# A change to a kernel

A Trainium2 kernel in Tile. Each change is traced through the code before it is run; then its result is given, and at the end why.

## The inputs

From the reference program:

~~~python
D_MODEL = 1024
BATCH = 1
SEQ = 512
DEPTH = 1
CHUNK = 64
HEAD_DIM = 64
H_SB = 8
H_CH = 8
W_SB = H_SB * HEAD_DIM
W_CH = H_CH * HEAD_DIM
MIX_WIDTH = W_SB + W_CH
LOOKBACK = 8
BAND = (LOOKBACK + 1) * CHUNK
REL_CLIP = 128
Q_BLOCK = 128
D_FF = 2816
PLE_DIM = 256
EPS = 1e-6
NEG_INF = -1e30
kernel_name = "hybrid_stickbreak_chunkattn_macaron_block"
_drawn_inputs = setup_inputs
def setup_inputs(seed: int = 0) -> dict:
    key = jax.random.key(seed)
    ks = jax.random.split(key, 24)
    f32 = jnp.float32
    def w(k, shape, fan_in):
        return jax.random.normal(k, shape, f32) * (fan_in ** -0.5)
    def gain(k, n):
        return 1.0 + 0.05 * jax.random.normal(k, (DEPTH, n), f32)
    return {
        "x": jax.random.normal(ks[0], (BATCH, SEQ, D_MODEL), f32),
        "p": jax.random.normal(ks[1], (DEPTH, BATCH, SEQ, PLE_DIM), f32),
        "g_ffn1_pre": gain(ks[2], D_MODEL),
        "g_ffn1_post": gain(ks[3], D_MODEL),
        "w_ffn1_gate": w(ks[4], (DEPTH, D_MODEL, D_FF), D_MODEL),
        "w_ffn1_up": w(ks[5], (DEPTH, D_MODEL, D_FF), D_MODEL),
        "w_ffn1_down": w(ks[6], (DEPTH, D_FF, D_MODEL), D_FF),
        "g_mix_pre": gain(ks[7], D_MODEL),
        "g_mix_post": gain(ks[8], D_MODEL),
        "w_in": w(ks[9], (DEPTH, D_MODEL, 3 * MIX_WIDTH), D_MODEL),
        "g_out_sb": gain(ks[10], W_SB),
        "g_out_ch": gain(ks[11], W_CH),
        "rel_bias": 0.02 * jax.random.normal(ks[12], (DEPTH, H_CH, 2 * REL_CLIP + 1), f32),
        "w_out": w(ks[13], (DEPTH, MIX_WIDTH, D_MODEL), MIX_WIDTH),
        "g_ffn2_pre": gain(ks[14], D_MODEL),
        "g_ffn2_post": gain(ks[15], D_MODEL),
        "w_ffn2_gate": w(ks[16], (DEPTH, D_MODEL, D_FF), D_MODEL),
        "w_ffn2_up": w(ks[17], (DEPTH, D_MODEL, D_FF), D_MODEL),
        "w_ffn2_down": w(ks[18], (DEPTH, D_FF, D_MODEL), D_FF),
        "w_ple_proj": w(ks[19], (DEPTH, PLE_DIM, D_MODEL), PLE_DIM),
        "w_ple_gate": w(ks[20], (DEPTH, D_MODEL, D_MODEL), D_MODEL),
        "g_ple_post": gain(ks[21], D_MODEL),
    }
def setup_inputs(seed=0):
    import zlib
    import numpy as np
    out = dict(_drawn_inputs(seed))
    spreads = {}
    factors = {'rel_bias': 8.0, 'g_ffn2_pre': 2.837, 'g_ffn2_post': 4.064, 'g_ple_post': 2.999}
    for name, (base, spread) in spreads.items():
        noise = np.random.default_rng([zlib.crc32(name.encode()), seed]).standard_normal(out[name].shape)
        drawn = base * np.exp(spread * noise) if base else spread * noise
        out[name] = __import__('jax').numpy.asarray(drawn.astype(out[name].dtype))
    for name, factor in factors.items():
        out[name] = (out[name] * factor).astype(out[name].dtype)
    return out
~~~

## The kernel

This version passes the check below. Parts that the changes do not touch are left out, as marked.

~~~python
from contextlib import ExitStack, contextmanager
import numpy as np
import concourse.bass as bass
import concourse.tile as tile
from concourse import mybir
from concourse._compat import with_exitstack
F32 = mybir.dt.float32
F32R = mybir.dt.float32r
I32 = mybir.dt.int32
AF = mybir.ActivationFunctionType
ALU = mybir.AluOpType
PSUM = bass.MemoryType.PSUM
P = 128
T = 512
HT = 256
D = 1024
KD = 8
DFF = 2816
KF = 22
EPS = 1e-6
LOOK = 3
RAW = 2
LAG_T = 3
LAG_AV = 5
START = 15
FILL = (2, 4, 3, 4, 3, 3, 2, 2, 4, 3, 2, 2, 3, 3, 2, 3, 4, 3, 2, 0, 4, 3, 2, 2, 2, 3, 4, 3, 4, 3, 3, 2, 3, 2, 1, 3, 3, 4, 4, 3, 2, 4, 2, 3, 3, 2, 4, 2, 3, 3, 1, 1, 1, 4, 3, 1, 3, 0, 0, 1, 0, 1, 1, 0, 1, 0, 0, 0, 0)
G_F1PRE, G_F1POST, G_MPRE, G_MPOST, G_F2PRE, G_F2POST, G_SB, G_CH = 0, 8, 16, 24, 32, 40, 48, 52
HALVES = ((0, HT), (HT, T))
PLAIN = 4
PAIRS = (KF - PLAIN) // 2
GROUPS = ((0, PLAIN), (4, 10), (10, 16), (16, KF))
BUILD = 3
GAPS = (("U0", 0), ("U2", 0), ("U4", 0), ("U3", 0), ("U6", 0), ("U5", 0), ("s0", 2), ("s2", 0), ("U1", 0))
ORDER = (0, 1, 2, 4, 3, 6, 5)
LAST = 6
N1, Q1A, Q1B, NMA, NMB = (1, 25, 35), (13, 20), (8, 21), (34, 51), (68, 81)
QMA, QMB, N2A, N2B, Q2A, Q2B = (7, 13), (14, 21), (45, 73), (74, 77), (14, 21), (9, 14)
NO0, NO1 = (1, 6, 2), (5, 4)
DUP = True
ACT_SCALE = (0, 1)
B_AT, B_FIRST, NEXT_AT = 5, 0, (5, 7, 7, 7)
WARM = 9
TAIL_ROOT = 3
PLAN = (("v", 0, 0), ("v", 0, 1), ("qk", 2), ("qk", 3), ("v", 1, 0), ("qk", 4), ("qk", 5), ("qk", 6), ("v", 1, 1), ("qk", 7))
@with_exitstack
def block_kernel(ctx, tc, xT, pT, gains, ident_d, bias_d, wgu1, wst1, wd1, wdst1, wqk, wv, wo, wgu2, wst2, wd2, wdst2, wpp, wpg, gple, out):
    nc = tc.nc
    pe, act, dve, pool = nc.tensor, nc.scalar, nc.vector, nc.gpsimd
    cp = ctx.enter_context(tc.tile_pool(name="const", bufs=1))
    wp = ctx.enter_context(tc.tile_pool(name="wp", bufs=4))
    up = ctx.enter_context(tc.tile_pool(name="up", bufs=1))
    up.tile([P, 48], F32, name="place", tag="place", bufs=1)
    tp = ctx.enter_context(tc.tile_pool(name="tp", bufs=4))
    pp = ctx.enter_context(tc.tile_pool(name="pp", bufs=2, space=PSUM))
    ctx.enter_context(tc.manual_schedule(engines={mybir.EngineType.PE}))
    h = cp.tile([P, KD, T], F32, name="h")
    ident = cp.tile([P, P], F32, name="ident")
    ones = cp.tile([P, P], F32, name="ones")
    gt = cp.tile([P, 64], F32, name="gt")
    acc = cp.tile([P, T], F32, name="acc")
    Rpre = cp.tile([P, T], F32, name="Rpre")
    eps = cp.tile([P, 1], F32, name="eps")
    Rc, rq = cp.tile([P, 4], F32, name="Rc"), cp.tile([P, 8], F32, name="rq")
    Rq, nRq = rq[:, 0:4], rq[:, 4:8]
    def psum(tag, name, cols=T):
        return pp.tile([P, cols], F32, name=name, tag=tag, bufs=2)
    def tmp(name, tag):
        return tp.tile([P, T], F32, name=name, tag=f"t{tag}", bufs=1)
    def small(name):
        return tp.tile([P, 4], F32, name=name, tag=name.rstrip("01"), bufs=1)
    def gcol(base, k):
        return gt[:, base + k:base + k + 1]
    chunks = []
    def ffn_order():
        items = []
        for p in range(PAIRS):
            items.append((p,))
            for g in range(1, len(GROUPS) - 1):
                if p == (GROUPS[g][1] - PLAIN) // 2:
                    items += [(g, q) for q in range(2)]
        places = {7 * n + 2 * i: ("p", op, item) for n, item in enumerate(items) for i, op in enumerate(ORDER)}
        plain = [("d", 0, m) for m in range(KD)]
        for place, d in zip((-2, -1, 1, 3, 5), plain[3:]):
            places[place] = d
        for n, step in zip((9, 11, 13), (("e", len(GROUPS) - 1, 0), ("e", len(GROUPS) - 1, 1), ("more", 0, 0))):
            places[7 * len(items) - 7 + n] = step
        return [("e", 0, m) for m in range(3)] + [places[i] for i in sorted(places)]
    ffn_steps = ffn_order()
    def ffn_chunks(w_gu, w_st, w_d, w_dst, first=0):
        chunks.extend((w_gu[c], 1024) for c in range(first, 4 + 2 * PLAIN - 4))
        for kind, a, b in ffn_steps:
            if kind == "more":
                continue
            if kind != "p":
                chunks.append((w_d[a, b], (GROUPS[a][1] - GROUPS[a][0]) * P))
            elif len(b) == 1:
                chunks.append((w_st[b[0]], (a, b, 1024)))
            else:
                chunks.append((w_dst[b[0] - 1, b[1]], (a, b, 768)))
        chunks.extend((w_d[len(GROUPS) - 1, m], (GROUPS[-1][1] - GROUPS[-1][0]) * P) for m in range(KD - LAST, KD))
    ffn_chunks(wgu1, wst1, wd1, wdst1)
    mixer_at = len(chunks)
    qk_chunks = [(wqk[g, i, j], 1024) for g in range(2) for i in range(4) for j in range(2)]
    v_chunks = [(wv[g, i, c], 1024) for g in range(2) for i in range(2) for c in range(2)]
    chunks.extend(qk_chunks[:4])
    for kind, *at in PLAN:
        if kind == "qk":
            chunks.extend(qk_chunks[2 * at[0]:2 * at[0] + 2])
        else:
            chunks.extend(v_chunks[4 * at[0] + 2 * at[1]:4 * at[0] + 2 * at[1] + 2])
    out_chunks = [(wo[g, c], 1024) for g in range(2) for c in range(4)]
    lead_chunks = [(wgu2[c], 1024) for c in range(4)]
    chunks.extend(out_chunks[:4 + B_FIRST] + lead_chunks + out_chunks[4 + B_FIRST:])
    lead_at = len(chunks) - 8 + B_FIRST
    ffn_chunks(wgu2, wst2, wd2, wdst2, 4)
    deep = set(range(mixer_at, lead_at + 8 - B_FIRST))
    ple_at = len(chunks)
    chunks.append((pT, 1024))
    chunks.extend((wpp[c], 1024) for c in range(2))
    chunks.extend((wpg[c], 1024) for c in range(8))
    deep.update(range(ple_at, len(chunks)))
    raws, splits, marks = {}, {}, {}
    tp.tile([P, 8], F32, name="pad", tag="pad", bufs=1)
    pos, n_dma, n_split = [0], [0], [0]
    SUMS = {0: ("x", (0, 0), (1, 0)), 1: ("r", (0, 1), None), 2: ("x", None, (1, 1)), 3: ("x", None, (0, 1)),
            4: ("y", (1, 1), (1, 0)), 5: ("x", None, None), 6: ("y", None, None)}
    running = {}
    def emit_dma(cuts=1, queues=(nc.sync,)):
        i = n_dma[0]
        src, n = chunks[i]
        n_dma[0] += 1
        if isinstance(n, tuple):
            op, item, n = n
            kind, block, _ = SUMS[op]
            if block is None:
                return
            r = wp.tile([P, 1024], F32, name=f"w{kind}{i}", tag=f"w{kind}", bufs={"x": 3, "y": 1, "r": RAW}[kind])
            nc.sync.dma_start(out=r[:, :n], in_=src[block[0], block[1]])
            if kind == "r":
                raws[i] = r
            else:
                running[kind, item] = r
            return
        tag = "wx" if i in deep and (i - (ple_at if i >= ple_at else mixer_at)) % 5 < 3 else "wr"
        r = wp.tile([P, 1024], F32, name=f"wr{i}", tag=tag, bufs={"wx": 3, "wr": RAW}[tag])
        for q in range(cuts):
            queues[q % len(queues)].dma_start(out=r[:, q * n // cuts:(q + 1) * n // cuts], in_=src[:, q * n // cuts:(q + 1) * n // cuts])
        raws[i] = r
    apart = {lead_at + j: None for j in range(4)}
    def emit_split(cuts=1, between=None):
        i = n_split[0]
        src, n = chunks[i]
        n_split[0] += 1
        add = None
# ... lines 155 to 160 left out
        if i in apart:
            splits[i] = apart[i]()
            for q, (hi, lo) in enumerate(zip(*splits[i])):
                split_to(hi[:], lo[:], r[:, q * T:(q + 1) * T])
            return
        if i in late:
            hi, lo = late[i]()
        else:
            hi, lo = (wp.tile([P, 1024], F32R, name=f"w{q}{i}", tag=f"w{q}", bufs=4) for q in "hl")
        for q in range(cuts):
            a, b = q * n // cuts, (q + 1) * n // cuts
            with behind("evac"):
                marks["split"] = split_to(hi[:, a:b], lo[:, a:b], r[:, a:b])
            if between is not None and q == 0:
                between()
        splits[i] = (hi, lo)
        if add is not None:
            sum_in(r[:, :n], src[add[0], add[1]])
    def sum_in(r, block):
        pool.dma_start(out=r, in_=block, accum_op=ALU.add)
    late = {}
    def ensure(i):
        i = min(i, len(chunks) - 1)
        while n_split[0] <= i:
            while n_dma[0] < min(n_split[0] + (5 if n_dma[0] in deep else RAW), len(chunks)):
                emit_dma()
            emit_split()
    def get(look=LOOK):
        while pos[0] in apart:
            pos[0] += 1
        i = pos[0]
        pos[0] += 1
        ensure(i + look)
        return splits.pop(i)
    pending = []
    def at(n, fn):
        pending.append([n, fn])
    def mm3(ps, hi, lo, mh, ml, start, stop, skip=False):
        pe.matmul(ps, hi, mh, start=start, stop=False, skip_group_check=skip)
        pe.matmul(ps, hi, ml, start=False, stop=False, skip_group_check=skip)
        pe.matmul(ps, lo, mh, start=False, stop=stop, skip_group_check=skip)
        for item in list(pending):
            item[0] -= 1
            if item[0] == 0:
                pending.remove(item)
                item[1]()
    def chain(name, a, c0, c1, n, R, root=False):
        b0, b1 = c0 // P, c1 // P
        ps = psum("T", f"{name}_ss", 4)
        for b in range(b0, b1):
            pe.matmul(ps[:, b:b + 1], a[:, b * P:(b + 1) * P], ones[:, 0:1], start=True, stop=True)
        rsqrt(ps, b0, b1, n, R, root)
    def rsqrt(ps, b0, b1, n, R, root=False):
# ... lines 214 to 237 left out
    def preload(ins):
        marks["table"] = ins
        with behind("table"):
            act.activation(small("nx")[:, 0:1], eps[:], AF.Sqrt)
    def bcast(name, R, c0, c1, tag="T"):
        ps = psum(tag, f"{name}_rb")
# ... lines 244 to 251 left out
        return ps
    def add_sq(name, src, first, c0, c1):
        if first:
            act.activation(acc[:, c0:c1], src, AF.Square)
        else:
            q = tmp(f"{name}_sq", 2)
            marks["sq"] = (act.activation(q[:, c0:c1], src, AF.Square).ins,
                           dve.tensor_tensor(acc[:, c0:c1], acc[:, c0:c1], q[:, c0:c1], ALU.add).ins)
    def split_to(hi, lo, src, g=None):
        if g is None:
            a = act.copy(hi, src)
            b = dve.tensor_tensor(lo, src, hi.bitcast(F32), ALU.subtract)
        else:
            a = act.activation(hi, src, AF.Copy, scale=g)
            b = dve.scalar_tensor_tensor(lo, src, g, hi.bitcast(F32), ALU.mult, ALU.subtract)
        return a.ins, b.ins
    @contextmanager
    def behind(*names):
        with ExitStack() as stack:
            for name in names:
                for ins in marks.get(name, ()):
                    stack.enter_context(tc.issue_after(ins))
            yield
    def split_h(u, k, c0, c1, gpre):
        return split_to(u[0][:, k, c0:c1], u[1][:, k, c0:c1], h[:, k, c0:c1], None if gpre is None else gcol(gpre, k))
    def squares(name, c0, c1):
        for k in range(KD):
            add_sq(f"{name}_{k}", h[:, k, c0:c1], k == 0, c0, c1)
    def both_squares(name):
        for hf, (c0, c1) in enumerate(HALVES):
            squares(f"{name}{hf}", c0, c1)
    def pre_norm(name, c0, c1, n_sum, n_bcast, root=True, then=None):
        def sums():
            chain(name, acc, c0, c1, D, Rc, root)
        def spread():
            ps = bcast(name, Rc, c0, c1)
            act.copy(Rpre[:, c0:c1], ps[:, c0:c1])
            if then is not None:
                then()
        at(n_sum, sums)
        at(n_bcast, spread)
    def post(name, f, c0, c1, n_sum, n_bcast, gpost, u=None, gpre=None, then=None):
        R = []
        def sums():
            R.append(small("post_R"))
            chain(name, acc, c0, c1, D, R[0], True)
        def spread():
            ps = bcast(name, R[0], c0, c1)
            for k in range(KD):
                t = tmp(f"{name}_t{k}", k % 2)
                dve.scalar_tensor_tensor(t[:, c0:c1], f[:, k, c0:c1], gcol(gpost, k), ps[:, c0:c1], ALU.mult, ALU.mult)
                dve.tensor_tensor(h[:, k, c0:c1], h[:, k, c0:c1], t[:, c0:c1], ALU.add)
                marks[name, k] = split_h(u, k, c0, c1, gpre)
            if then is not None:
                then()
        at(n_sum, sums)
        at(n_bcast, spread)
    def big(name, at, dtype=F32R):
        return up.tile([P, KD, T], dtype, name=name, tag=f"u{at}")
    def new_u(name, a, b):
        return [big(f"{name}_hi", a), big(f"{name}_lo", b)]
# ... lines 313 to 316 left out
        for hf, (c0, c1) in enumerate(halves):
# ... lines 318 to 335 left out
    def ffn(name, u, sp, pl, go, gpre, sa, sb, fa):
        U, W = {}, {}
        def unit(nm, tag, bufs=1, dtype=F32):
            return sp.tile([P, 1024], dtype, name=f"{name}_{nm}", tag=tag, bufs=bufs)
        def half4(t):
            return t.rearrange("p (k c) -> p k c", k=4)
        def two(t):
            return t.rearrange("p (a c) -> p a c", a=2)
        for tag, gap in GAPS:
            if gap:
                sp.tile([P, 8 * gap], F32, name=f"{name}_gap{tag}", tag=f"gap{tag}", bufs=1)
            for q in "hl":
                unit(f"at{tag}{q}", (f"s{q}{tag[1]}" if tag[0] == "s" else f"{tag}{q}"), 1, F32R)
        def block(i, j):
            return W["un"][:, 4 * j:4 * j + 4, HT * i:HT * (i + 1)]
        def normed(i, j):
            if "un" not in W:
                W["un"] = big(f"{name}_un", fa, F32)
            for k in range(4 * j, 4 * j + 4):
                c = slice(HT * i, HT * (i + 1))
                dve.scalar_tensor_tensor(W["un"][:, k, c], h[:, k, c], gcol(gpre, k), Rpre[:, c], ALU.mult, ALU.mult)
        def operand(i, src):
            hi, lo = (half4(unit(f"U{i}{q}", f"U{i}{q}", 1, F32R)) for q in "hl")
            marks["built"] = split_to(hi, lo, src)
            U[i] = hi, lo
        def work(q):
            W[q] = half4(unit(f"w{q}", "b", 3))
            return W[q]
        def s1():
            dve.tensor_tensor(work(1), block(1, 1), block(1, 0), ALU.subtract)
            operand(2, W[1])
        def s2():
            dve.scalar_tensor_tensor(work(2), W[1], -1.0, block(0, 0), ALU.mult, ALU.subtract)
        def s4():
            dve.scalar_tensor_tensor(work(4), W[2], -1.0, block(0, 1), ALU.mult, ALU.subtract)
            operand(4, W[4])
            with behind("built"):
                operand(3, W[2])
        def s3():
            dve.tensor_tensor(work(3), block(0, 0), block(1, 0), ALU.subtract)
            operand(6, W[3])
        s, grp = {}, {}
        def s_tiles(m):
            if m < PLAIN:
                return [two(unit(f"s{q}{m}", f"s{q}{m}", 1, F32R)) for q in "hl"]
            tag = {0: "s{}2", 2: "s{}0", 4: "U1{}"}[m - GROUPS[-1][0]]
            return [two(unit(f"s{q}{m}", tag.format(q), 1, F32R)) for q in "hl"]
        V = {op: {} for op in range(7)}
        def keep_blocks(g, r, bt):
            if r == 0:
                grp[g] = [big(f"{name}_v{q}{g}", at)[:].rearrange("p a c -> p (a c)") for q, at in enumerate((sb, fa))]
                grp[g] += [unit(f"v{tag}{g}", tag, 1, F32R) for tag in ("sh0", "sl0", "sh2")]
            v0, v1, v2, v3, v4 = grp[g]
            def entries(t, c0, n):
                return t[:, c0:c0 + 512 * n].rearrange("p (h o c) -> p h o c", h=2, o=n)
            e2 = entries(v2, 0, 2) if r == 2 else entries(v1, 2048 + 1024 * r, 2)
            e4 = entries(v1, 0, 4) if r == 2 else entries(v0, 2048 * r, 4)
            e1 = entries(v4, 0, 1) if r == 2 else entries(v3, 512 * r, 1)
            b4 = bt.rearrange("p a (t c) -> p (a t) c", t=2)
            split_to(e2[:, 0], e2[:, 1], b4[:, 0::2])
            w = half4(unit(f"vw{g}{r}", "b", 3))
            dve.tensor_tensor(w[:, 0:2], b4[:, 0::3], b4[:, 1:2].broadcast_to([P, 2, HT]), ALU.subtract)
            dve.scalar_tensor_tensor(w[:, 2], w[:, 1], -1.0, b4[:, 0], ALU.mult, ALU.subtract)
            dve.scalar_tensor_tensor(w[:, 3], w[:, 2], -1.0, b4[:, 2], ALU.mult, ALU.subtract)
            split_to(e4[:, 0], e4[:, 1], w)
            split_to(e1[:, 0], e1[:, 1], b4[:, 3:4])
            for e, ops in ((e2, (0, 1)), (e4, (6, 2, 3, 4)), (e1, (5,))):
                for i, op in enumerate(ops):
                    V[op][r] = e[:, 0, i], e[:, 1, i]
        def keep(m, b, c0=0, c1=T, t0=0, t1=2):
            g = next(g for g, (k0, k1) in enumerate(GROUPS) if k0 <= m < k1)
            if 0 < g < len(GROUPS) - 1:
                return keep_blocks(g, (m - GROUPS[g][0]) // 2, b)
            if m not in s:
                hi, lo = s_tiles(m)
                for q in range(2):
                    s[m + q] = hi[:, q, :], lo[:, q, :]
                s[m, m + 1] = hi, lo
            hi, lo = s[m, m + 1]
            return split_to(hi[:, t0:t1, c0:c1], lo[:, t0:t1, c0:c1], b[:, t0:t1, c0:c1])
        plain_b = {}
        def plain(m, pg, pu):
# ... lines 418 to 430 left out
        steps = [lambda: normed(0, 0), lambda: normed(0, 1), lambda: operand(0, block(0, 0)),
                 lambda: operand(1, block(0, 1)), lambda: normed(1, 0), lambda: normed(1, 1), s1, s2, s4, s3,
                 lambda: operand(5, block(1, 1))]
        def build():
            if steps:
                with behind("split", "norm", "plain", "built"):
                    steps.pop(0)()
        def whole():
            for c in range(2):
                plain(c, pl[2 * c], pl[2 * c + 1])
            marks.pop("built", None)
            for _ in range(2):
                build()
# ... lines 444 to 446 left out
        st, waiting, done = {}, [], {0}
        def kept(p, bt):
            m = PLAIN + 2 * p
            if any(k1 <= m for g, (_, k1) in enumerate(GROUPS) if g not in done):
                waiting.append((m, bt))
            else:
                keep(m, bt)
        def banks(op, item):
            d = st.setdefault(item, {})
            if op in (0, 1, 2):
                d["abc"[op]] = psum("ABz"[op], f"{name}_{'abc'[op]}{'_'.join(map(str, item))}")
            return d, d["a"], d["abcacaa"[op]]
        def product(op, item):
            if len(item) == 2:
                return down_product(op, item)
            p, = item
            d, a, ps = banks(op, item)
            while op not in U:
                build()
            hi, lo = get(0)
            uh, ul = U[op]
            for t in range(2):
                for k in range(4):
                    q = slice((4 * t + k) * P, (4 * t + k + 1) * P)
                    mm3(ps[:, t * HT:(t + 1) * HT], hi[:, q], lo[:, q], uh[:, k, :], ul[:, k, :],
                        op < 3 and t == 0 and k == 0, t == 1 and k == 3, skip=True)
            if op == 1:
                g0 = d["g0"] = tmp(f"{name}_g0{p}", p % 2)
                marks["evac"] = (act.copy(g0[:], ps[:]).ins, dve.tensor_tensor(g0[:], a[:], g0[:], ALU.add).ins)
                act.activation(g0[:], g0[:], AF.Silu)
            elif op == 2:
                d["y"] = sp.tile([P, T], F32, name=f"{name}_y{p}", tag="y", bufs=2)
                marks["evac"] = act.copy(d["y"][:], ps[:]).ins,
            elif op == 3:
                x = tmp(f"{name}_x{p}", 3)
                marks["evac"] = (act.copy(x[:], d["c"][:]).ins, dve.tensor_tensor(x[:], a[:], x[:], ALU.add).ins)
                d["bt"] = two(unit(f"b{PLAIN + 2 * p}", "b", 3))
                out(d["bt"][:, :, :HT], x, d["g0"])
                if p == PAIRS - 1:
                    keep(PLAIN + 2 * p, d["bt"], 0, HT)
            elif op == 6:
                marks["evac"] = dve.tensor_tensor(d["y"][:], a[:], d["y"][:], ALU.add).ins,
            elif op == 5:
                g1 = tmp(f"{name}_g1{p}", 2)
                if p < PAIRS - 1:
                    marks["evac"] = act.activation(g1[:], a[:], AF.Silu).ins,
                    out(d["bt"][:, :, HT:], d["y"], g1)
                    kept(p, st.pop(item)["bt"])
                    ensure(pos[0] - 1 + LOOK)
                    return
                for t in range(2):
                    c = slice(t * HT, (t + 1) * HT)
                    act.activation(g1[:, c], a[:, c], AF.Silu)
                    dve.scalar_tensor_tensor(d["bt"][:, t, HT:], d["y"][:, c], -1.0, g1[:, c], ALU.mult, ALU.mult)
                    marks["evac"] = keep(PLAIN + 2 * p, d["bt"], HT, T, t, t + 1)
                preload(marks["evac"])
            ensure(pos[0] - 1 + LOOK)
        SIGNS = {0: (0, 0, ALU.add), 1: (0, 0, ALU.add), 2: (1, 1, ALU.subtract), 3: (0, 1, ALU.subtract),
                 4: (0, 1, ALU.subtract), 6: (1, 1, ALU.subtract), 5: (1, 0, ALU.add)}
        def down_product(op, item):
            g, q = item
            _, _, ps = banks(op, item)
            hi, lo = get(0)
            at_ = [(t, k) for t in range(2) for k in range(2)] + [(t, 2) for t in range(2)]
            for t, k in at_:
                c = slice((3 * t + k) * P, (3 * t + k + 1) * P)
                mm3(ps[:, t * HT:(t + 1) * HT], hi[:, c], lo[:, c], *V[op][k],
                    op < 3 and (t, k) == (0, 0), (t, k) == (1, 2), skip=True)
            i, n, sign = SIGNS[op]
            dst = f[:, 2 * q + 4 * n:2 * q + 4 * n + 2, HT * i:HT * (i + 1)]
            marks["evac"] = dve.tensor_tensor(dst, dst, two(ps), sign).ins,
            if op == ORDER[-1] and q == 1:
                done.add(g)
                for m, bt in waiting:
                    keep(m, bt)
                waiting.clear()
            ensure(pos[0] - 1 + LOOK)
        def out(dst, x, g):
            dve.scalar_tensor_tensor(dst, two(x), -1.0, two(g), ALU.mult, ALU.mult)
        def down(ps, w, g, c0, c1, ks=None, last=True):
            hi, lo = w
            k0, k1 = GROUPS[g]
            for k in ks or range(k0, k1):
                q = slice((k - k0) * P, (k - k0 + 1) * P)
                sh, sl = s[k]
                mm3(ps[:, c0:c1], hi[:, q], lo[:, q], sh[:, c0:c1], sl[:, c0:c1],
                    k == k0, k == k1 - 1, skip=ks is not None)
        def f_out(ps, m, c0, c1):
            dve.tensor_tensor(f[:, m, c0:c1], f[:, m, c0:c1], ps[:, c0:c1], ALU.add)
            add_sq(f"{name}_f{m}_{c0}", f[:, m, c0:c1], m == 0, c0, c1)
        def used(nm, i):
            return lambda: [unit(f"{nm}{q}", f"U{i}{q}", 1, F32R) for q in "hl"]
        base = pos[0] + 2 * (PLAIN - 2)
        with_chunk = [step for step in ffn_steps if step[0] != "more"]
        for n, (kind, x, y) in enumerate(with_chunk):
            if kind == "e" and x and y == 0:
                late[base + n] = used(f"e{y}", y)
        for j, i in enumerate((2, 4, 3, 6, 5, 0)):
            late[base + len(with_chunk) + j] = used(f"last{j}", i)
        for m in range(2, PLAIN):
            pair = []
            for c in range(2):
                hi, lo = get()
                ps = psum("zA"[m % 2], f"{name}_p{m}_{c}")
                for k in range(KD):
                    mm3(ps[:], hi[:, k * P:(k + 1) * P], lo[:, k * P:(k + 1) * P],
                        u[0][:, k, :], u[1][:, k, :], k == 0, k == KD - 1)
                pair.append(ps)
            plain(m, *pair)
        for n in range(len(steps)):
            at(1 + BUILD * n, build)
        f, head = big(f"{name}_f", sa, F32), []
        def begun(w, ps, g, y):
            k0, k1 = GROUPS[g]
            cut = k0 + 2 if g == 0 else k1 - 2
            if g and y:
                down(ps, w, g, 0, T, range(k0, k0 + 2))
                more.append(lambda: down(ps, w, g, 0, T, range(k0 + 2, cut)))
            else:
                down(ps, w, g, 0, T, range(k0, cut))
            return lambda c0=0, c1=T, ks=range(cut, k1): down(ps, w, g, c0, c1, ks)
        more = []
        for kind, x, y in ffn_steps:
            if kind == "p":
                product(x, y)
                continue
            if kind == "more":
                more.pop()()
                continue
            w, ps = get(), psum("BBz"[y] if kind == "e" else "zB"[y % 2], f"{name}_d{x}{y}")
            if kind == "e":
                head.append((ps, begun(w, ps, x, y)))
                if x == 0 and y == 2:
                    for m, (ps, rest) in enumerate(head):
                        rest()
                        act.copy(f[:, m, :], ps[:])
                    head = []
                continue
            down(ps, w, x, 0, T)
            act.copy(f[:, y, :], ps[:])
        for _, rest in head:
            rest(0, HT)
        for k in range(KF - 2, KF):
            for _, rest in head:
                rest(HT, T, (k,))
        for y, (ps, _) in enumerate(head):
            f_out(ps, y, 0, T)
        last = [get() for _ in range(LAST)]
        marks.pop("evac")
        ensure(pos[0] + 3)
        def tail(hf):
            c0, c1 = HALVES[hf]
            for j in range(LAST):
                m = KD - LAST + j
                ps = psum("Az"[(m + hf) % 2], f"{name}_dt{m}_{hf}")
                down(ps, last[j], len(GROUPS) - 1, c0, c1)
                f_out(ps, m, c0, c1)
        tail(0)
        return f, tail
    dve.memset(ones[:], 1.0)
    pool.memset(eps[:], EPS)
    warm = psum("T", "warm", P)
    for _ in range(WARM):
        pe.matmul(warm[:], ones[:], ones[:], start=True, stop=True)
    u = new_u("u1", 0, 1)
    def first_x():
        with behind("split"):
            marks["evac"] = split_h(u, 0, 0, T, G_F1PRE)
    for j in range(4):
        if j == 0:
            nc.sync.dma_start(out=gt[:, :56], in_=gains)
        nc.sync.dma_start(out=h[:, 2 * j, :], in_=xT[2 * j * P:(2 * j + 1) * P, :])
        if j < RAW:
            emit_dma(1 if j else 2, (nc.sync,) if j else (nc.scalar, nc.sync))
# ... lines 621 to 630 left out
        else:
            nc.sync.dma_start(out=ident[:], in_=ident_d)
    for base in (G_F1POST, G_F2POST):
        dve.tensor_scalar(gt[:, base:base + 8], gt[:, base:base + 8], 0.5, None, ALU.mult)
    def begin_f1(done):
        def first_squares():
            with behind("first"):
                squares("n1", 0, T)
        at(N1[0], first_squares)
        pre_norm("n1", 0, T, *N1[1:], root=False, then=done)
    pl, go = ffn_lead("f1", u, [(0, T)], begin_f1)
    with tc.tile_pool(name="s1", bufs=1, reuse_waits="tile") as sp:
        f, tail = ffn("f1", u, sp, pl, go, G_F1PRE, 0, 1, 2)
        um = new_u("um", 1, 2)
        post("q1a", f, 0, HT, *Q1A, G_F1POST, um, G_MPRE)
        tail(1)
    with tc.tile_pool(name="mx", bufs=1, reuse_waits="tile") as mp:
        vt = {}
        qk_w = [get(3 - j) for j in range(4)]
        pq = [psum("Az"[c // 2], f"pj00{c}") for c in range(4)]
        post("q1b", f, HT, T, *Q1B, G_F1POST, um, G_MPRE, then=lambda: both_squares("nm"))
        pre_norm("nma", 0, HT, *NMA)
        pre_norm("nmb", HT, T, *NMB, then=lambda: first_heads())
        for hf, (c0, c1) in enumerate(HALVES):
            order = [(k, c) for k in range(KD) for c in range(4)]
            if hf:
                order[16:] = [(k, c) for c in range(4) for k in range(4, KD)]
            for k, c in order:
                hi, lo = qk_w[c]
                mm3(pq[c][:, c0:c1], hi[:, k * P:(k + 1) * P], lo[:, k * P:(k + 1) * P],
                    um[0][:, k, c0:c1], um[1][:, k, c0:c1], k == 0, k == KD - 1)
        def first_heads():
            dve.tensor_scalar(Rq[:], Rc[:], 0.125, None, ALU.mult)
            dve.tensor_scalar(nRq[:], Rc[:], -0.125, None, ALU.mult)
            with behind("sq"):
                qks[0], qks[1] = qk_out(0, 0, pq[:2]), qk_out(0, 1, pq[2:])
        def qk_out(g, i, pss):
            top, bot = slice(0, 64), slice(64, P)
            def tile_(name):
                return mp.tile([P, T], F32R, name=f"{name}{g}{i}", tag=name, bufs=2)
# ... lines 671 to 708 left out
        def values(g, i, tag):
            t = mp.tile([P, 4, 4, 2, 64], F32R, name=f"v{g}{i}", tag="v", bufs=3)
# ... lines 711 to 726 left out
        def scores(g, hd, qi, qk):
            qd, ql, ks = qk
            r = hd % 2
            w = T - qi * P
            ps = psum("z", f"z{g}{hd}{qi}")
            pe.matmul(ps[:, :w], qd[r][:, qi * P:(qi + 1) * P], ks[r][:, qi * P:], start=True, stop=False)
            pe.matmul(ps[:, :w], ql[r][:, qi * P:(qi + 1) * P], ks[r][:, qi * P:], start=False, stop=True)
            return ps, w
        def a_tile(g, hd, qi):
            return mp.tile([P, T - qi * P], F32, name=f"a{g}{hd}{qi}", tag=f"a{qi}", bufs=2)
        def weights_sb(hd, qi, qk):
            ps, w = scores(0, hd, qi, qk)
            nm = f"{hd}{qi}"
            be = mp.tile([P, T], F32, name=f"be{nm}", tag="be", bufs=2)
            fa = mp.tile([P, T], F32, name=f"fa{nm}", tag="fa", bufs=2)
# ... lines 742 to 752 left out
        def weights_ch(hd, qi, qk):
            if qi == 0:
                bias_t[hd] = mp.tile([P, T], F32, name=f"bi{hd}", tag="fa", bufs=2)
# ... lines 756 to 759 left out
            zb = mp.tile([P, T], F32, name=f"zb{nm}", tag="be", bufs=2)
            a = a_tile(1, hd, qi)
            mx, sm = (mp.tile([P, 1], F32, name=f"{q}{nm}", tag=q, bufs=2) for q in ("mx", "sm"))
# ... lines 763 to 771 left out
        def turn(g, hd, j, aw):
            w = (j + 1) * P
            pt = psum("T", f"pt{g}{hd}{j}")
            for qi in range(j + 1):
                pe.transpose(pt[:, qi * P:(qi + 1) * P], aw[qi][:, (j - qi) * P:(j - qi + 1) * P], ident[:])
            th = mp.tile([P, T], F32R, name=f"th{g}{hd}{j}", tag="th", bufs=3)
            tl = mp.tile([P, T], F32R, name=f"tl{g}{hd}{j}", tag="tl", bufs=3)
            marks["turn"] = split_to(th[:, :w], tl[:, :w], pt[:, :w], None)
            return th, tl
        def attend(g, hd, j, th, tl):
# ... lines 782 to 792 left out
            if hd == 0:
                o_raw[g] = mp.tile([P, 4, T], F32, name=f"oraw{g}", tag="v" if g else "ob", bufs=3 if g else 1)
# ... lines 795 to 800 left out
        def norm_a(g):
            o_R[g] = small(f"Ro{g}")
            chain(f"no{g}", acc, 0, T, 512, o_R[g], root=g == 1)
        def norm_b(g):
            ps = bcast(f"no{g}", o_R[g], 0, T, "T")
            if g:
                halves = [mp.tile([P, 2, 2, T], F32R, name=f"oB{q}", tag=tag, bufs=n) for q, (tag, n) in enumerate((("v", 3), ("ob", 1)))]
# ... lines 808 to 815 left out
        def norm_c(g, i, rb):
            t = o_raw[g][:, i, :]
            dve.scalar_tensor_tensor(t, t, gcol(G_CH if g else G_SB, i), rb[:], ALU.mult, ALU.mult)
            marks["o"] = split_to(*o_n[g][i], t)
        pw, w_o, mix_f = {}, {}, []
        def w_out(m, ps, kk, c0, c1, start, stop):
            hi, lo = w_o[m // 2, kk]
            for k in range(4):
                q = ((m % 2) * 4 + k) * P
                oh, ol = o_n[kk][k]
                mm3(ps, hi[:, q:q + P], lo[:, q:q + P], oh[:, c0:c1], ol[:, c0:c1],
                    start and k == 0, stop and k == 3, skip=True)
                yield
        def mix_out(m, hf):
            f = mix_f[0]
            c0, c1 = HALVES[hf]
# ... lines 832 to 843 left out
        def lead_tiles(j):
            t = [mp.tile([P, T], F32R, name=f"lead{j}{q}", tag=tags[j][q], bufs=tags[j][4]) for q in range(4)]
            return t[:2], t[2:]
# ... lines 847 to 863 left out
        def fill(n):
            for _ in range(n):
                next(work, None)
        def work_list():
            for n, (kind, *at) in enumerate(PLAN):
                yield from project(*at) if kind == "qk" else values(*at, "A" if n else "B")
            mix_f.append(big("fm", 1, F32))
            yield from w_out_a()
        work = work_list()
        items, turned = {}, {}
# ... lines 874 to 914 left out
        def prefetch(i, k):
            with behind(("qmb", k)):
                ensure(i)
        for i, k in enumerate(NEXT_AT):
            at(40, lambda i=pos[0] + i, k=k: prefetch(i, k))
        def begin_f2(done):
            post("qmb", f, HT, T, *QMB, G_MPOST, u, G_F2PRE, then=lambda: both_squares("n2"))
            pre_norm("n2a", 0, HT, *N2A)
            pre_norm("n2b", HT, T, *N2B, then=done)
        pl, go = ffn_lead("f2", u, HALVES, begin_f2)
    with tc.tile_pool(name="s2", bufs=1, reuse_waits="tile") as sp:
        f, tail = ffn("f2", u, sp, pl, go, G_F2PRE, 2, 0, 1)
        hs = new_u("hs", 0, 1)
        post("q2a", f, 0, HT, *Q2A, G_F2POST, hs)
        tail(1)
    with tc.tile_pool(name="pl", bufs=1, reuse_waits="tile") as lp:
        e = lp.tile([P, 4, D], F32, name="e")
        ht = lp.tile([P, 4, D], F32, name="ht")
        gb = lp.tile([P, D], F32, name="gb")
        sums = lp.tile([P, 16], F32, name="sums")
        nc.sync.dma_start(out=gb[:], in_=gple.partition_broadcast(P))
        post("q2b", f, HT, T, *Q2B, G_F2POST, hs)
        ph, pl_ = get()
        for fh in range(2):
            hi, lo = get()
            for tb in range(4):
                ps = psum("ABz"[(4 * fh + tb) % 3], f"pe{fh}{tb}")
                for k in range(2):
                    q = slice(k * T + tb * P, k * T + (tb + 1) * P)
                    mm3(ps[:], ph[:, q], pl_[:, q], hi[:, k * T:(k + 1) * T], lo[:, k * T:(k + 1) * T], k == 0, k == 1)
                act.copy(e[:, tb, fh * T:(fh + 1) * T], ps[:])
        def gate(ps, w, tb, k, c0=0, c1=T):
            hi, lo = w[k // 2]
            q = slice(k % 2 * T + c0, k % 2 * T + c1)
            t = slice(tb * P, (tb + 1) * P)
            mm3(ps[:, c0:c1], hs[0][:, k, t], hs[1][:, k, t], hi[:, q], lo[:, q], k == 0, k == KD - 1)
        def gate_out(ps, fh, tb, c0=0, c1=T, final=False, gx=None):
# ... lines 952 to 966 left out
        def turn_h(tb, c):
            ps = psum("z", f"ht{tb}{c}")
            for k in range(4):
                pe.transpose(ps[:, k * P:(k + 1) * P], h[:, 4 * c + k, tb * P:(tb + 1) * P], ident[:])
            act.copy(ht[:, tb, c * T:(c + 1) * T], ps[:])
        ws = [get() for _ in range(4)]
        for hf in range(2):
# ... lines 974 to 982 left out
        for tb in range(4):
            R = small("post_R")
            gx = lp.tile([P, T], F32, name=f"gx{tb}", tag="gx", bufs=2)
# ... lines 986 to 991 left out
            for c0, c1 in ((0, T), (T, D)) if tb < 3 else ((0, T), (T, T + HT), (T + HT, D)):
                src = e[:, tb, c0:c1] if c0 < T else gx[:, c0 - T:c1 - T]
                dve.scalar_tensor_tensor(e[:, tb, c0:c1], src, R[:, tb:tb + 1], ht[:, tb, c0:c1], ALU.mult, ALU.add)
                nc.sync.dma_start(out=out[tb * P:(tb + 1) * P, c0:c1], in_=e[:, tb, c0:c1])
_ARGS = ["xT", "pT", "gains", "ident", "bias", "wgu1", "wst1", "wd1", "wdst1", "wqk", "wv", "wo", "wgu2", "wst2", "wd2", "wdst2", "wpp", "wpg", "gple"]
def _cols(g):
    return np.asarray(g).reshape(-1, P).T
def _gate_up(a, b):
    w = np.stack([np.asarray(a)[0], np.asarray(b)[0]])
    w = w.reshape(2, KD, P, KF, P)
    lead = w[:, :, :, :2].reshape(2, 4, 2, P, 2, P).transpose(1, 3, 2, 4, 0, 5).reshape(4, P, KD * P)
    rest = w[:, :, :, 2:PLAIN].transpose(3, 0, 2, 1, 4).reshape(2 * PLAIN - 4, P, KD * P)
    w = w[:, :, :, PLAIN:].reshape(2, 2, 4, P, PAIRS, 2, P).transpose(4, 0, 1, 3, 5, 2, 6)
    return np.concatenate([lead, rest]), w.reshape(PAIRS, 2, 2, P, KD * P)
def _down(w):
    w = np.asarray(w)[0].reshape(KF, P, KD, P)
    a = np.zeros((len(GROUPS), KD, P, 6, P), np.float32)
    for g, (k0, k1) in enumerate(GROUPS):
        a[g, :, :, :k1 - k0] = w[k0:k1].transpose(2, 1, 0, 3)
    b = [w[k0:k1].reshape(3, 2, P, 2, 2, 2, P).transpose(4, 3, 1, 2, 5, 0, 6) for k0, k1 in GROUPS[1:-1]]
    return a.reshape(len(GROUPS), KD, P, 6 * P), np.stack(b).reshape(len(b), 2, 2, 2, P, 6 * P)
def _bias_tiles(rel):
    r = np.arange(P)[:, None]
    c = np.arange(T)[None, :]
    idx = np.clip(c - r, -128, 128) + 128
    idx = np.where((c < 64) & (r >= 64), 257, idx)
    tab = np.concatenate([np.asarray(rel)[0], np.full((8, 1), -1e30, np.float32)], axis=1)
    return tab[:, idx]
def _layout(i):
    a = {}
    a["xT"] = np.asarray(i["x"])[0][::-1].T
    a["pT"] = np.asarray(i["p"])[0, 0][::-1].T.reshape(2, P, T).transpose(1, 0, 2).reshape(P, 2 * T)
    a["gains"] = np.concatenate([_cols(i[n]) for n in (
        "g_ffn1_pre", "g_ffn1_post", "g_mix_pre", "g_mix_post", "g_ffn2_pre", "g_ffn2_post",
        "g_out_sb", "g_out_ch")], axis=1)
# ... lines 1027 to 1047 left out
def kernel(**inputs):
# ... lines 1049 to 1053 left out
    for name in _ARGS:
        a = np.ascontiguousarray(laid[name])
        arrays[f"in_{name}_dram"] = a
        args.append(nc.dram_tensor(f"in_{name}_dram", a.shape, mybir.dt.from_np(a.dtype), kind="ExternalInput").ap())
    args.append(nc.dram_tensor("out_0_dram", (T, D), F32, kind="ExternalOutput").ap())
# ... lines 1059 to 1063 left out
~~~

## The check

Each version is built for the chip and then run in the instruction-level simulator with its race detector on. The run must end, and the outputs must be finite and agree with the reference within bounds. A version can fail by a data race, a semaphore race, a deadlock, NaN or inf, wrong values, a read of memory that it has not written, or a refusal by the build. The simulator fills memory that was never written with NaN and refuses most reads of bytes that still belong to an earlier tile. Tile gives a tile its slot at its first write; tiles of one tag take their slots in the order in which the code first writes them, while other ready work may be reordered; a deadlock over slots is found when the kernel is built. The race detector takes semaphore waits and drains, with what follows from them, as order. Queue order serves between TensorE's matmuls and transposes, except in the row-tile case below; on another engine it does not order a compute instruction's write after an earlier compute instruction's read, whatever the distance. It also counts as data races, when nothing orders them, two engines on one PSUM bank and 32-partition quadrant, reads included; two matmuls from different row tiles of one tiling mode into one bank and quadrant; and two Pool instructions in which different Q7 cores both read or both write the same 16 partitions, the cores being counted from each operand's start partition. A wait on an engine's compute instruction covers its earlier compute instructions. Most reads of SBUF or PSUM bytes last written under another tensor's name are refused, padding included.

## Change 1, to the kernel above

~~~diff
--- before.py
+++ after.py
@@ -28,11 +28,10 @@
 HALVES = ((0, HT), (HT, T))
 PLAIN = 4
 PAIRS = (KF - PLAIN) // 2
-GROUPS = ((0, PLAIN), (4, 10), (10, 16), (16, KF))
+GROUPS = ((0, PLAIN), (4, 10), (10, 16), (16, 20), (20, KF))
 BUILD = 3
 GAPS = (("U0", 0), ("U2", 0), ("U4", 0), ("U3", 0), ("U6", 0), ("U5", 0), ("s0", 2), ("s2", 0), ("U1", 0))
 ORDER = (0, 1, 2, 4, 3, 6, 5)
-LAST = 6
 N1, Q1A, Q1B, NMA, NMB = (1, 25, 35), (13, 20), (8, 21), (34, 51), (68, 81)
 QMA, QMB, N2A, N2B, Q2A, Q2B = (7, 13), (14, 21), (45, 73), (74, 77), (14, 21), (9, 14)
 NO0, NO1 = (1, 6, 2), (5, 4)
@@ -82,22 +81,27 @@
         plain = [("d", 0, m) for m in range(KD)]
         for place, d in zip((-2, -1, 1, 3, 5), plain[3:]):
             places[place] = d
-        for n, step in zip((9, 11, 13), (("e", len(GROUPS) - 1, 0), ("e", len(GROUPS) - 1, 1), ("more", 0, 0))):
-            places[7 * len(items) - 7 + n] = step
-        return [("e", 0, m) for m in range(3)] + [places[i] for i in sorted(places)]
-    ffn_steps = ffn_order()
+        end = 7 * len(items) + 6
+        x, y = items[-2:]
+        late_ops = [places.pop(7 * (len(items) - n) + 2 * i) for n in (2, 1) for i in (5, 6)]
+        for n, m in enumerate((0, 1, 4, 5, 2, 3, 6, 7)):
+            places[7 * len(items) - 5 + 2 * (n // 2) + n % 2 / 2 + 0.25] = ("t", 0, m)
+        steps = [("e", 0, m) for m in range(3)] + [places[i] for i in sorted(places)]
+        (x6, x5, y6, y5), t = late_ops, [("t", 1, m) for m in range(KD)]
+        return steps, [x6, x5, *t[4:6], y6, *t[0:2], y5, *t[6:8], *t[2:4]]
+    ffn_steps, ffn_rest = ffn_order()
     def ffn_chunks(w_gu, w_st, w_d, w_dst, first=0):
         chunks.extend((w_gu[c], 1024) for c in range(first, 4 + 2 * PLAIN - 4))
-        for kind, a, b in ffn_steps:
-            if kind == "more":
-                continue
-            if kind != "p":
-                chunks.append((w_d[a, b], (GROUPS[a][1] - GROUPS[a][0]) * P))
+        for kind, a, b in ffn_steps + ffn_rest:
+            if kind == "t":
+                if (a, b) == (0, 0):
+                    chunks.extend((w_d[KD + c], 1024) for c in range(2))
+            elif kind != "p":
+                chunks.append((w_d[b], PLAIN * P))
             elif len(b) == 1:
                 chunks.append((w_st[b[0]], (a, b, 1024)))
             else:
-                chunks.append((w_dst[b[0] - 1, b[1]], (a, b, 768)))
-        chunks.extend((w_d[len(GROUPS) - 1, m], (GROUPS[-1][1] - GROUPS[-1][0]) * P) for m in range(KD - LAST, KD))
+                chunks.append((w_dst[b[0] - 1, b[1]], (a, b, (GROUPS[b[0]][1] - GROUPS[b[0]][0]) * P)))
     ffn_chunks(wgu1, wst1, wd1, wdst1)
     mixer_at = len(chunks)
     qk_chunks = [(wqk[g, i, j], 1024) for g in range(2) for i in range(4) for j in range(2)]
@@ -135,7 +139,7 @@
             if block is None:
                 return
             r = wp.tile([P, 1024], F32, name=f"w{kind}{i}", tag=f"w{kind}", bufs={"x": 3, "y": 1, "r": RAW}[kind])
-            nc.sync.dma_start(out=r[:, :n], in_=src[block[0], block[1]])
+            nc.sync.dma_start(out=r[:, :n], in_=src[block[0], block[1]][:, :n])
             if kind == "r":
                 raws[i] = r
             else:
@@ -175,7 +179,7 @@
                 between()
         splits[i] = (hi, lo)
         if add is not None:
-            sum_in(r[:, :n], src[add[0], add[1]])
+            sum_in(r[:, :n], src[add[0], add[1]][:, :n])
     def sum_in(r, block):
         pool.dma_start(out=r, in_=block, accum_op=ALU.add)
     late = {}
@@ -378,8 +382,7 @@
         def s_tiles(m):
             if m < PLAIN:
                 return [two(unit(f"s{q}{m}", f"s{q}{m}", 1, F32R)) for q in "hl"]
-            tag = {0: "s{}2", 2: "s{}0", 4: "U1{}"}[m - GROUPS[-1][0]]
-            return [two(unit(f"s{q}{m}", tag.format(q), 1, F32R)) for q in "hl"]
+            return [two(unit(f"s{q}{m}", f"U1{q}", 1, F32R)) for q in "hl"]
         V = {op: {} for op in range(7)}
         def keep_blocks(g, r, bt):
             if r == 0:
@@ -397,9 +400,17 @@
             dve.tensor_tensor(w[:, 0:2], b4[:, 0::3], b4[:, 1:2].broadcast_to([P, 2, HT]), ALU.subtract)
             dve.scalar_tensor_tensor(w[:, 2], w[:, 1], -1.0, b4[:, 0], ALU.mult, ALU.subtract)
             dve.scalar_tensor_tensor(w[:, 3], w[:, 2], -1.0, b4[:, 2], ALU.mult, ALU.subtract)
-            split_to(e4[:, 0], e4[:, 1], w)
-            split_to(e1[:, 0], e1[:, 1], b4[:, 3:4])
-            for e, ops in ((e2, (0, 1)), (e4, (6, 2, 3, 4)), (e1, (5,))):
+            parts = [(e2, (0, 1)), (e4, (6, 2, 3, 4)), (e1, (5,))]
+            if g == len(GROUPS) - 2:
+                e3, e6 = entries(v0, 1536 * r, 3), entries(v4, 512 * r, 1)
+                split_to(e3[:, 0], e3[:, 1], w[:, 1:4])
+                split_to(e1[:, 0], e1[:, 1], b4[:, 3:4])
+                split_to(e6[:, 0], e6[:, 1], w[:, 0:1])
+                parts[1:2] = [(e3, (2, 3, 4)), (e6, (6,))]
+            else:
+                split_to(e4[:, 0], e4[:, 1], w)
+                split_to(e1[:, 0], e1[:, 1], b4[:, 3:4])
+            for e, ops in parts:
                 for i, op in enumerate(ops):
                     V[op][r] = e[:, 0, i], e[:, 1, i]
         def keep(m, b, c0=0, c1=T, t0=0, t1=2):
@@ -507,11 +518,11 @@
             g, q = item
             _, _, ps = banks(op, item)
             hi, lo = get(0)
-            at_ = [(t, k) for t in range(2) for k in range(2)] + [(t, 2) for t in range(2)]
-            for t, k in at_:
-                c = slice((3 * t + k) * P, (3 * t + k + 1) * P)
+            n = (GROUPS[g][1] - GROUPS[g][0]) // 2
+            for t, k in [(t, k) for t in range(2) for k in range(2)] + [(t, k) for k in range(2, n) for t in range(2)]:
+                c = slice((n * t + k) * P, (n * t + k + 1) * P)
                 mm3(ps[:, t * HT:(t + 1) * HT], hi[:, c], lo[:, c], *V[op][k],
-                    op < 3 and (t, k) == (0, 0), (t, k) == (1, 2), skip=True)
+                    op < 3 and (t, k) == (0, 0), (t, k) == (1, n - 1), skip=True)
             i, n, sign = SIGNS[op]
             dst = f[:, 2 * q + 4 * n:2 * q + 4 * n + 2, HT * i:HT * (i + 1)]
             marks["evac"] = dve.tensor_tensor(dst, dst, two(ps), sign).ins,
@@ -531,18 +542,27 @@
                 sh, sl = s[k]
                 mm3(ps[:, c0:c1], hi[:, q], lo[:, q], sh[:, c0:c1], sl[:, c0:c1],
                     k == k0, k == k1 - 1, skip=ks is not None)
-        def f_out(ps, m, c0, c1):
+        last, begun_half = [], set()
+        def last_part(hf, m):
+            if not last:
+                last.extend([get(), get()])
+            c0, c1 = HALVES[hf]
+            hi, lo = last[m // 4]
+            ps = psum(("TB" if hf == 0 else "Bz")[m % 2], f"{name}_dt{m}_{hf}")
+            k0, k1 = GROUPS[-1]
+            for k in range(k0, k1):
+                q = slice((m % 4 * 2 + k - k0) * P, (m % 4 * 2 + k - k0 + 1) * P)
+                sh, sl = s[k]
+                mm3(ps[:, c0:c1], hi[:, q], lo[:, q], sh[:, c0:c1], sl[:, c0:c1], k == k0, k == k1 - 1)
             dve.tensor_tensor(f[:, m, c0:c1], f[:, m, c0:c1], ps[:, c0:c1], ALU.add)
-            add_sq(f"{name}_f{m}_{c0}", f[:, m, c0:c1], m == 0, c0, c1)
+            add_sq(f"{name}_f{m}_{c0}", f[:, m, c0:c1], hf not in begun_half, c0, c1)
+            begun_half.add(hf)
         def used(nm, i):
             return lambda: [unit(f"{nm}{q}", f"U{i}{q}", 1, F32R) for q in "hl"]
         base = pos[0] + 2 * (PLAIN - 2)
-        with_chunk = [step for step in ffn_steps if step[0] != "more"]
-        for n, (kind, x, y) in enumerate(with_chunk):
-            if kind == "e" and x and y == 0:
-                late[base + n] = used(f"e{y}", y)
-        for j, i in enumerate((2, 4, 3, 6, 5, 0)):
-            late[base + len(with_chunk) + j] = used(f"last{j}", i)
+        n = next(n for n, step in enumerate(ffn_steps) if step[0] == "t")
+        for j, i in enumerate((2, 4)):
+            late[base + n + j] = used(f"last{j}", i)
         for m in range(2, PLAIN):
             pair = []
             for c in range(2):
@@ -556,52 +576,29 @@
         for n in range(len(steps)):
             at(1 + BUILD * n, build)
         f, head = big(f"{name}_f", sa, F32), []
-        def begun(w, ps, g, y):
-            k0, k1 = GROUPS[g]
-            cut = k0 + 2 if g == 0 else k1 - 2
-            if g and y:
-                down(ps, w, g, 0, T, range(k0, k0 + 2))
-                more.append(lambda: down(ps, w, g, 0, T, range(k0 + 2, cut)))
-            else:
-                down(ps, w, g, 0, T, range(k0, cut))
-            return lambda c0=0, c1=T, ks=range(cut, k1): down(ps, w, g, c0, c1, ks)
-        more = []
         for kind, x, y in ffn_steps:
             if kind == "p":
                 product(x, y)
                 continue
-            if kind == "more":
-                more.pop()()
+            if kind == "t":
+                last_part(x, y)
                 continue
             w, ps = get(), psum("BBz"[y] if kind == "e" else "zB"[y % 2], f"{name}_d{x}{y}")
             if kind == "e":
-                head.append((ps, begun(w, ps, x, y)))
-                if x == 0 and y == 2:
-                    for m, (ps, rest) in enumerate(head):
-                        rest()
+                down(ps, w, 0, 0, T, range(0, 2))
+                head.append((ps, w))
+                if y == 2:
+                    for m, (ps, w) in enumerate(head):
+                        down(ps, w, 0, 0, T, range(2, PLAIN))
                         act.copy(f[:, m, :], ps[:])
-                    head = []
                 continue
             down(ps, w, x, 0, T)
             act.copy(f[:, y, :], ps[:])
-        for _, rest in head:
-            rest(0, HT)
-        for k in range(KF - 2, KF):
-            for _, rest in head:
-                rest(HT, T, (k,))
-        for y, (ps, _) in enumerate(head):
-            f_out(ps, y, 0, T)
-        last = [get() for _ in range(LAST)]
-        marks.pop("evac")
-        ensure(pos[0] + 3)
-        def tail(hf):
-            c0, c1 = HALVES[hf]
-            for j in range(LAST):
-                m = KD - LAST + j
-                ps = psum("Az"[(m + hf) % 2], f"{name}_dt{m}_{hf}")
-                down(ps, last[j], len(GROUPS) - 1, c0, c1)
-                f_out(ps, m, c0, c1)
-        tail(0)
+        def tail():
+            for kind, x, y in ffn_rest:
+                (product if kind == "p" else last_part)(x, y)
+            marks.pop("evac")
+            ensure(pos[0] + 3)
         return f, tail
     dve.memset(ones[:], 1.0)
     pool.memset(eps[:], EPS)
@@ -643,7 +640,7 @@
         f, tail = ffn("f1", u, sp, pl, go, G_F1PRE, 0, 1, 2)
         um = new_u("um", 1, 2)
         post("q1a", f, 0, HT, *Q1A, G_F1POST, um, G_MPRE)
-        tail(1)
+        tail()
     with tc.tile_pool(name="mx", bufs=1, reuse_waits="tile") as mp:
         vt = {}
         qk_w = [get(3 - j) for j in range(4)]
@@ -926,7 +923,7 @@
         f, tail = ffn("f2", u, sp, pl, go, G_F2PRE, 2, 0, 1)
         hs = new_u("hs", 0, 1)
         post("q2a", f, 0, HT, *Q2A, G_F2POST, hs)
-        tail(1)
+        tail()
     with tc.tile_pool(name="pl", bufs=1, reuse_waits="tile") as lp:
         e = lp.tile([P, 4, D], F32, name="e")
         ht = lp.tile([P, 4, D], F32, name="ht")
@@ -1005,11 +1002,14 @@
     return np.concatenate([lead, rest]), w.reshape(PAIRS, 2, 2, P, KD * P)
 def _down(w):
     w = np.asarray(w)[0].reshape(KF, P, KD, P)
-    a = np.zeros((len(GROUPS), KD, P, 6, P), np.float32)
-    for g, (k0, k1) in enumerate(GROUPS):
-        a[g, :, :, :k1 - k0] = w[k0:k1].transpose(2, 1, 0, 3)
-    b = [w[k0:k1].reshape(3, 2, P, 2, 2, 2, P).transpose(4, 3, 1, 2, 5, 0, 6) for k0, k1 in GROUPS[1:-1]]
-    return a.reshape(len(GROUPS), KD, P, 6 * P), np.stack(b).reshape(len(b), 2, 2, 2, P, 6 * P)
+    a = np.zeros((KD + 2, P, KD * P), np.float32)
+    a[:KD, :, :PLAIN * P] = w[:PLAIN].transpose(2, 1, 0, 3).reshape(KD, P, PLAIN * P)
+    a[KD:] = w[GROUPS[-1][0]:].reshape(2, P, 2, 4, P).transpose(2, 1, 3, 0, 4).reshape(2, P, KD * P)
+    b = np.zeros((len(GROUPS) - 2, 2, 2, 2, P, 6 * P), np.float32)
+    for g, (k0, k1) in enumerate(GROUPS[1:-1]):
+        t = w[k0:k1].reshape((k1 - k0) // 2, 2, P, 2, 2, 2, P).transpose(4, 3, 1, 2, 5, 0, 6)
+        b[g, ..., :(k1 - k0) * P] = t.reshape(2, 2, 2, P, (k1 - k0) * P)
+    return a, b
 def _bias_tiles(rel):
     r = np.arange(P)[:, None]
     c = np.arange(T)[None, :]
~~~

### Trace

1. The hunks, in order.
   - `GROUPS` gains a fifth group. The middle groups are (4,10), (10,16), (16,20) and the last is (20,22). `LAST` goes.
   - `ffn_order` drops the "e"/"more" end steps. It pops four late product steps, adds eight `("t", 0, m)` steps and returns a second list, `ffn_rest`.
   - `ffn_chunks` walks `ffn_steps + ffn_rest`. It gives two 1024-wide chunks at the first "t" and variable widths for down products.
   - `emit_dma` and `emit_split` slice the source blocks to `[:, :n]`.
   - `s_tiles` puts m=20 in tag `U1`.
   - `keep_blocks` gives group 3 its own layout: `e3` in v0, `e6` in v4.
   - `down_product` takes n = 2 or 3 blocks.
   - `last_part` replaces `f_out` (PSUM tags T, B, z); `late` maps two chunks to U2 and U4.
   - `tail` runs `ffn_rest`; both calls lose their argument.
   - `_down` repacks `wd` and `wdst`.

2. The step list. PAIRS = 9. The items are (0),(1),(2),(3),(1,0),(1,1),(4),(5),(6),(2,0),(2,1),(7),(8),(3,0),(3,1), which is 15 items, with item n at places 7n+2i.
   - Pair 8 (n=12) runs at 84..96.
   - x=(3,0) is n=13: op0 91, op1 93, op2 95, op4 97, op3 99, with op6 at 101 and op5 at 103 popped.
   - y=(3,1) is n=14: 98, 100, 102, 104, 106, with op6 at 108 and op5 at 110 popped.
   - The "t" steps sit at 100.25 to 106.75.
   - `ffn_rest` is x6, x5, t4, t5, y6, t0, t1, y5, t6, t7, t2, t3.

3. Is `f` complete where `last_part` adds to it? Half 0, m 0,1 needs x op0 and op1 (93), and is used at 100.25. m 4,5 needs x op4 and op3 (99), used at 102.25. m 2,3 needs y op1 (100), used at 104.25. m 6,7 needs y op3 (106), used at 106.25. In half 1, m 4,5 needs x6, m 0,1 needs x5, m 6,7 needs y6 and m 2,3 needs y5; each stands earlier in `ffn_rest`. `begun_half` makes the first square of each half overwrite `acc`. The values agree.

4. Group 3 operands. Pair 6 (m=16) waits for group 2, whose op5 with q=1 is at 70+12 = 82; pair 7's `kept` runs at 89, before x op0 at 91. Columns: e3 at v0 0..1536 and 1536..3072, e2 at v1 2048..4096, e1 in v3 and e6 in v4, 512 each. Does writing `um` (tags u1, u2) hit the operands of the late products? Ops 6 and 5 read only v4 and v3, tags `sh2` and `sl0`, so u1 and u2 are free after y op3. v2 of group 3 is never written and never read.

5. Chunk indices. Each "e", "d" and "p" step takes one chunk, and the two wide chunks stand at the first "t", where `last.extend([get(), get()])` takes them. `late[base + n + j]` names these two. U2 is last read by pair 8 op2 (88) and U4 by pair 8 op4 (90); the splits come at about 97 or later. U1 is last read at 86, and m=20 is first written at 92. These hold.

6. PSUM tags. Both A banks are held by x and y until x5 and y5, and no "t" step takes A. T, B and z are each evacuated by a DVE add before two further uses. Nothing blocks here on the printed lines.

7. The running weight sums. `emit_dma` makes the tile with `bufs={"x": 3, "y": 1, "r": RAW}[kind]`. `SUMS[4]` is `("y", (1, 1), (1, 0))`: op 4 loads a fresh `wy` tile, and after its split `sum_in` adds block (1,0) into it. `SUMS[6]` is `("y", None, None)`: `emit_dma` returns without loading, so op 6 has no tile of its own and can only use `running["y", item]`. The line of `emit_split` that picks `r` is left out, but no raw tile is made for op 6. A `wy` tile therefore lives from its item's op 4 to that item's op 6 split, and there is one slot.

8. In the old order, x op4 is at 97, x op6 at 101 and y op4 at 104. The load for y4 is emitted at most RAW = 2 chunks ahead of the splits. The chunks run x6 (101), y2 (102), x5 (103), y4 (104), so x6's split already stands before y4's load, and the single slot passes on. An earlier pair of items behaves the same: item n's op6 is at 7n+10 and item n+1's op4 at 7n+13.

9. In the new order the chunks run x4 (97), y0, x3, y1, W0, W1, y2 (102), y4 (104), y3 (106), x6, x5, y6, y5. x's `wy` tile takes the only slot at x4. y4's load, the first write of y's `wy` tile, now stands two chunks before x6. Can the lookahead put x6's split ahead of it? `emit_split` walks `n_split` in order and `ensure` emits a chunk's load before its split, so y4's load and split always precede x6's split in the code.

10. Could the scheduler still run x6's split early? Split tiles in neither `late` nor `apart` take tags `wh` and `wl` (`tag=f"w{q}"`), whose first writes keep code order, so y4's split into `wh` comes before x6's. The cycle: y4's load waits for the slot held by x's `wy` tile; that tile is released only after x6's split reads it; x6's split must follow y4's split in tag `wh`; y4's split needs y4's load. The PE order adds the same demand, since y4's product precedes x6's. No printed line breaks the cycle, and the diff leaves the `"y": 1` alone.

11. Tag `wx` with 3 buffers: pair 8 ends at 96, leaving x and y as two live tiles. That one holds.

12. Host layout: `a` is [10, P, 1024]; w[20:] is transposed to (half, P, 4, 2, P), matching column `m % 4 * 2 + k - k0`. `b` is padded to 768, and group 3 reads the first 512, matching n=2. Shapes agree.

13. Weighing. Arithmetic, indices, operand placement and PSUM all close. The one fault is the single `wy` slot, now asked for by y op4 while x's tile still waits for op6, which was moved later. It occurs on every schedule and already in the first FFN, and a cycle over slots is found when the kernel is built. The forecast is a deadlock.

Verdict before the run: it deadlocks (chance of passing: 4 in 100).

### Result

The version deadlocked.

~~~text
DeadlockException: Deadlock detected!
Tile wy117_3678 (needed by I-3679, InstDMACopy from kernel.py::142) is waiting for a slot of tag 'wy' of pool 'wp' (bufs=1); all of that tag's slots are held by wy110_3509.
Tile wr124_3809 (needed by I-3810, InstDMACopy from kernel.py::151) is waiting for a slot of tag 'wx' of pool 'wp' (bufs=3); all of that tag's slots are held by wr123_3807, wx104_3326, wx111_3540.
Tile wr131_4400 (needed by I-4401, InstDMACopy from kernel.py::151) is waiting for a slot of tag 'wr' of pool 'wp' (bufs=2); all of that tag's slots are held by wr126_3854, wr127_3873.
If the tiles on a line above must be live at the same time, raise bufs= for their tag or give some of them another tag.
  line 1059, in kernel: with tile.TileContext(nc, schedule_with_timeline_sim=True) as tc:
~~~

## Trying a fix

Steps 7 to 10 found this. `wy110_3509` belongs to x=(3,0), loaded at op 4; `wy117_3678` belongs to y=(3,1). One `wy` slot (`bufs=1`) cannot carry both, as x's op 6 is chunk 119. A repair needs storage for 117; the third `wx` slot is spare then.

~~~diff
--- before.py
+++ after.py
@@ -139,5 +139,6 @@
             if block is None:
                 return
-            r = wp.tile([P, 1024], F32, name=f"w{kind}{i}", tag=f"w{kind}", bufs={"x": 3, "y": 1, "r": RAW}[kind])
+            slot = "x" if kind == "y" and item == (len(GROUPS) - 2, 1) else kind
+            r = wp.tile([P, 1024], F32, name=f"w{kind}{i}", tag=f"w{slot}", bufs={"x": 3, "y": 1, "r": RAW}[slot])
             nc.sync.dma_start(out=r[:, :n], in_=src[block[0], block[1]][:, :n])
             if kind == "r":
~~~

Chunk 117 no longer waits for x6. At its load `wx` holds only 104 and 111, since pair 8 ends at chunk 109. Loads 123, 124 and 125 then wait for splits 120, 121 and 122, none of which needs a later load, so the other lines should clear. No byte is added, whereas a second `wy` slot costs 4 KiB in an almost full SBUF. Remaining risk: left-out lines of `emit_split`, or a race in the reordered tail hidden until now. Chance of passing: 80 in 100.

The patched version passed the check.

The run confirms that the build no longer stops and the results hold; it does not show how full SBUF is, and the patched version was not run on a chip. The patch cures the fault. It gives up the spare `wx` slot: load 123 now waits for split 120. "A repair needs storage for 117" is too strong, since y's op 4 behind x's op 6 would also do, against the change's order.

## Why change 1 failed

A slot passes to a tag's next tile only after the last use of the tile before, and tiles of one tag are first written in code order. `SUMS` fills `wy` at op 4 and still needs it at op 6. Before the change every op 6 stood in the interleaved steps, at 7n+10, ahead of the next item's op 4 at 7n+13, and that protected the single slot; `ffn_rest` took this away for x.

On a chip. The build stops while the instructions are being ordered, so no program exists and nothing reaches a chip.

The trace in hindsight. The forecast was right, by the real cause: steps 7, 9 and 10 found it. How `emit_split` uses the kept tile for op 6 rested on left-out lines; the message settles that x's tile was still held. Step 11, "That one holds.", names a tag that also shows a wait in the message. With x's and y's tiles live one slot stays spare, and the patched version passes with `"x": 3` although y's op 4 tile takes that slot, so the tag's size was not a fault. Step 8 is false where it says "In the old order, x op4 is at 97, x op6 at 101 and y op4 at 104." With the four old groups there are 13 items, (3, 0) and (3, 1) are not among them, and the last product, pair 8's op 5, stands at 96. Its places are those that x and y would have without the move into `ffn_rest`. Its general spacing is right, and the forecast does not rest on the false part. In step 10, "The PE order adds the same demand" does not hold: that order puts y4's product before x6's product, but it does not hold x6's split behind y4's split. The order of first writes in tag `wh` does that and closes the cycle.

To carry over. When steps are moved later in a fixed order, check each tag that has a tile filled at one step and last used at a moved one, and count the slots taken in between. When they are all taken, the last use that is to free a slot must not itself wait, through data or through the order of another tag, for the first write of the tile that needs the slot. A first write that merely stands earlier in the code than that last use, with no engine's fixed order tying the two, is only a wait, as load 124 before split 121 in the patched version.
